# Layer A's value-gate projection: the first 1024 columns moved to the seven-product block GEMM, with scratch carved out of a shared tile

A Trainium2 kernel in Tile, reviewed for correctness before it was run.

## The reference

~~~python
import jax, jax.numpy as jnp
from jax import lax
import numpy as np
D_MODEL = 2048
BATCH = 1
SEQ = 256
DEPTH = 2
N_A = DEPTH // 2
N_B = DEPTH - N_A
MIX_W = D_MODEL
MEM_HEADS = 4
MEM_HEAD_DIM = 128
MEM_W = MEM_HEADS * MEM_HEAD_DIM
CHUNK = 128
G_HEADS = 12
G_DIM = 128
G_W = G_HEADS * G_DIM
MLA_HEADS = 12
NOPE_DIM = 128
ROPE_DIM = 64
V_DIM = 128
Q_RANK = 512
KV_RANK = 512
Q_BLOCK = 128
ROPE_THETA = 10000.0
D_FF = 5632
CONV_W = 3
EPS = 1e-6
kernel_name = "yoco_gmlp_mla_memxattn_convffn"
def rmsnorm(x, g):
    x32 = x.astype(jnp.float32)
    y = x32 * lax.rsqrt(jnp.mean(x32 * x32, axis=-1, keepdims=True) + EPS)
    return (y * g.astype(jnp.float32)).astype(x.dtype)
def rope_tables(positions, dtype):
    inv = 1.0 / (ROPE_THETA ** (jnp.arange(0, ROPE_DIM, 2, dtype=jnp.float32) / ROPE_DIM))
    ang = positions.astype(jnp.float32)[..., None] * inv
    return jnp.cos(ang).astype(dtype), jnp.sin(ang).astype(dtype)
def apply_rope(x, cos, sin):
    x1, x2 = jnp.split(x, 2, axis=-1)
    return jnp.concatenate([x1 * cos - x2 * sin, x2 * cos + x1 * sin], axis=-1)
def spatial_gating(z_u, z_v, g_v, w_sp, b_sp):
    B, S, _ = z_u.shape
    u = jax.nn.gelu(z_u, approximate=False)
    v = rmsnorm(jax.nn.gelu(z_v, approximate=False), g_v)
    vb = v.reshape(B, S // CHUNK, CHUNK, G_HEADS, G_DIM)
    w = w_sp * jnp.tril(jnp.ones((CHUNK, CHUNK), w_sp.dtype))
    sv = jnp.einsum('gts,bnsgc->bntgc', w, vb) + b_sp.T[None, None, :, :, None]
    return u * sv.reshape(B, S, G_W)
def mla_attention(q_lat, g_q_lat, w_uq, w_uk, w_uv, c_kv, k_rope, cos, sin):
    B, S, _ = q_lat.shape
    q = (rmsnorm(q_lat, g_q_lat) @ w_uq).reshape(B, S, MLA_HEADS, NOPE_DIM + ROPE_DIM)
    q_nope = q[..., :NOPE_DIM]
    q_rope = apply_rope(q[..., NOPE_DIM:], cos[:, :, None, :], sin[:, :, None, :])
    n_blk = S // Q_BLOCK
    scale = (NOPE_DIM + ROPE_DIM) ** -0.5
    k_pos = jnp.arange(S)
    def to_blocks(t):
        return jnp.moveaxis(t.reshape(B, n_blk, Q_BLOCK, *t.shape[2:]), 1, 0)
    def block(args):
        qn, qr, i = args
        qa = jnp.einsum('bqhn,rhn->bqhr', qn, w_uk)
        s = (jnp.einsum('bqhr,bkr->bhqk', qa, c_kv)
             + jnp.einsum('bqhp,bkp->bhqk', qr, k_rope)).astype(jnp.float32) * scale
        q_pos = i * Q_BLOCK + jnp.arange(Q_BLOCK)
        s = jnp.where(k_pos[None, :] <= q_pos[:, None], s, -jnp.inf)
        p = jax.nn.softmax(s, axis=-1).astype(c_kv.dtype)
        o_lat = jnp.einsum('bhqk,bkr->bqhr', p, c_kv)
        return jnp.einsum('bqhr,rhv->bqhv', o_lat, w_uv)
    o = lax.map(block, (to_blocks(q_nope), to_blocks(q_rope), jnp.arange(n_blk)))
    return jnp.moveaxis(o, 0, 1).reshape(B, S, MLA_HEADS * V_DIM)
def memory_attention(q_m, mem, g_mem, w_mem_kv):
    B, S, _ = q_m.shape
    M = mem.shape[1]
    q = q_m.reshape(B, S, MEM_HEADS, MEM_HEAD_DIM)
    kv = rmsnorm(mem, g_mem) @ w_mem_kv
    k = kv[..., :MEM_W].reshape(B, M, MEM_HEADS, MEM_HEAD_DIM)
    v = kv[..., MEM_W:].reshape(B, M, MEM_HEADS, MEM_HEAD_DIM)
    s = jnp.einsum('bshd,bmhd->bhsm', q, k).astype(jnp.float32) * (MEM_HEAD_DIM ** -0.5)
    p = jax.nn.softmax(s, axis=-1).astype(v.dtype)
    return jnp.einsum('bhsm,bmhd->bshd', p, v).reshape(B, S, MEM_W)
def conv_ffn(h, w_up, cw, cb, w_down):
    S = h.shape[1]
    a = h @ w_up
    ap = jnp.pad(a, ((0, 0), (CONV_W - 1, 0), (0, 0)))
    c = sum(ap[:, k:k + S] * cw[k] for k in range(CONV_W)) + cb
    gate, val = c[..., :D_FF], c[..., D_FF:]
    return (jax.nn.silu(gate) * val) @ w_down
def setup_inputs(seed: int = 0) -> dict:
    key = jax.random.key(seed)
    ks = jax.random.split(key, 26)
    def nrm(k, shape, scale):
        return jax.random.normal(k, shape, jnp.float32) * scale
    def gain(k, shape):
        return 1.0 + 0.05 * jax.random.normal(k, shape, jnp.float32)
    D = D_MODEL
    return {
        "x": nrm(ks[0], (BATCH, SEQ, D), 1.0),
        "mem": nrm(ks[1], (BATCH, 256, D), 1.0),
        "positions": (jnp.arange(SEQ, dtype=jnp.int32)[None, :]
                      + jax.random.randint(ks[2], (BATCH, 1), 0, 1024, dtype=jnp.int32)),
        "g_mix": gain(ks[3], (DEPTH, D)),
        "g_ffn": gain(ks[4], (DEPTH, D)),
        "g_final": gain(ks[5], (D,)),
        "w_in_a": nrm(ks[6], (N_A, D, 2 * G_W + MEM_W), D ** -0.5),
        "g_v": gain(ks[7], (N_A, G_W)),
        "w_sp": nrm(ks[8], (N_A, G_HEADS, CHUNK, CHUNK), CHUNK ** -0.5),
        "b_sp": 1.0 + 0.1 * jax.random.normal(ks[9], (N_A, G_HEADS, CHUNK), jnp.float32),
        "g_kv": gain(ks[10], (D,)),
        "w_kv_a": nrm(ks[11], (D, KV_RANK + ROPE_DIM), D ** -0.5),
        "g_kv_lat": gain(ks[12], (KV_RANK,)),
        "w_in_b": nrm(ks[13], (N_B, D, Q_RANK + MEM_W), D ** -0.5),
        "g_q_lat": gain(ks[14], (N_B, Q_RANK)),
        "w_uq": nrm(ks[15], (N_B, Q_RANK, MLA_HEADS * (NOPE_DIM + ROPE_DIM)), Q_RANK ** -0.5),
        "w_uk": nrm(ks[16], (N_B, KV_RANK, MLA_HEADS, NOPE_DIM), KV_RANK ** -0.5),
        "w_uv": nrm(ks[17], (N_B, KV_RANK, MLA_HEADS, V_DIM), KV_RANK ** -0.5),
        "g_mem": gain(ks[18], (DEPTH, D)),
        "w_mem_kv": nrm(ks[19], (DEPTH, D, 2 * MEM_W), D ** -0.5),
        "w_out": nrm(ks[20], (DEPTH, MIX_W, D), MIX_W ** -0.5),
        "w_ffn_up": nrm(ks[21], (DEPTH, D, 2 * D_FF), D ** -0.5),
        "conv_w": nrm(ks[22], (DEPTH, CONV_W, 2 * D_FF), CONV_W ** -0.5),
        "conv_b": nrm(ks[23], (DEPTH, 2 * D_FF), 0.01),
        "w_ffn_down": nrm(ks[24], (DEPTH, D_FF, D), D_FF ** -0.5),
    }
def reference(x, mem, positions, g_mix, g_ffn, g_final, w_in_a, g_v, w_sp, b_sp,
              g_kv, w_kv_a, g_kv_lat, w_in_b, g_q_lat, w_uq, w_uk, w_uv,
              g_mem, w_mem_kv, w_out, w_ffn_up, conv_w, conv_b, w_ffn_down):
    cos, sin = rope_tables(positions, x.dtype)
    c_kv = None
    k_rope = None
    for l in range(DEPTH):
        if l == N_A:
            kv = rmsnorm(x, g_kv) @ w_kv_a
            c_kv = rmsnorm(kv[..., :KV_RANK], g_kv_lat)
            k_rope = apply_rope(kv[..., KV_RANK:], cos, sin)
        h = rmsnorm(x, g_mix[l])
        if l < N_A:
            z = h @ w_in_a[l]
            main = spatial_gating(z[..., :G_W], z[..., G_W:2 * G_W], g_v[l], w_sp[l], b_sp[l])
            q_m = z[..., 2 * G_W:]
        else:
            j = l - N_A
            z = h @ w_in_b[j]
            main = mla_attention(z[..., :Q_RANK], g_q_lat[j], w_uq[j], w_uk[j], w_uv[j],
                                 c_kv, k_rope, cos, sin)
            q_m = z[..., Q_RANK:]
        mo = memory_attention(q_m, mem, g_mem[l], w_mem_kv[l])
        x = x + jnp.concatenate([main, mo], axis=-1) @ w_out[l]
        x = x + conv_ffn(rmsnorm(x, g_ffn[l]), w_ffn_up[l], conv_w[l], conv_b[l], w_ffn_down[l])
    return rmsnorm(x, g_final)
_drawn_inputs = setup_inputs
def setup_inputs(seed=0):
    import zlib
    import numpy as np
    out = dict(_drawn_inputs(seed))
    spreads = {}
    factors = {'g_v': 3.061,
     'g_kv': 5.241,
     'g_kv_lat': 5.228,
     'g_q_lat': 8.0,
     'g_mem': 8.0,
     'conv_b': 6.249}
    for name, (base, spread) in spreads.items():
        noise = np.random.default_rng([zlib.crc32(name.encode()), seed]).standard_normal(out[name].shape)
        drawn = base * np.exp(spread * noise) if base else spread * noise
        out[name] = __import__('jax').numpy.asarray(drawn.astype(out[name].dtype))
    for name, factor in factors.items():
        out[name] = (out[name] * factor).astype(out[name].dtype)
    return out
~~~

## The kernel before

This version passed the check below.

Parts that the change does not touch are left out, as marked.

~~~python
import math
from contextlib import ExitStack, nullcontext
import concourse.bass as bass
import concourse.tile as tile
from concourse import mybir
from concourse.masks import make_identity
F32 = mybir.dt.float32
F32R = mybir.dt.float32r
I32 = mybir.dt.int32
BF16 = mybir.dt.bfloat16
AF = mybir.ActivationFunctionType
ALU = mybir.AluOpType
AX = mybir.AxisListType
P = 128
D = 2048
S = 256
NB = D // P
GH = 12
GW = GH * 128
MH = 4
MW = 512
FF = 5632
FB = FF // P
QR = 512
KR = 512
ROPE = 64
HALF = ROPE // 2
THETA = 10000.0
EPS = 1e-6
FF_GROUPS = (4, 4, 3)
PLACE = 19
WARM = 7
SEVEN = (3, 5, 1)
BOTH = ((0, 1, 2, 3, 4, 6, 5, 7), (3, 5)), ((0, 1, 2, 4, 3, 6, 7, 5), (1, 3, 5))
FIRST = (((0, 1, 2, 3, 4, 5), (3,)),)
def exact_pieces(value, bits, count):
    pieces, rest = [], value
    for _ in range(count):
        e = math.floor(math.log2(rest)) if rest > 0 else 0
        q = 2.0 ** (e - bits + 1)
        p = math.floor(rest / q) * q
        pieces.append(p)
        rest -= p
        if rest <= 0:
            break
    return pieces
def two_pi_pieces(scale, bits, count):
    from fractions import Fraction
    digits = Fraction(
        "6.283185307179586476925286766559005768394338798750211641949889184615632812572417997256069650684234136"
    ) * Fraction(scale)
    out = []
    rest = digits
    for _ in range(count):
        e = 0
        while Fraction(2) ** (e + 1) <= rest:
            e += 1
        while Fraction(2) ** e > rest:
            e -= 1
        q = Fraction(2) ** (e - bits + 1)
        p = (rest // q) * q
        out.append(float(p))
        rest -= p
    return out
class Pending(list):
    def some(self):
        for f in self.pop(0) if self else ():
            f()
    def ask(self, steps, counts):
        for n in counts:
            self.append(steps[:n])
            steps = steps[n:]
        assert not steps
class Turn:
    def __init__(self, nc, p, small, n):
        self.nc, self.p, self.n = nc, p, n
        self.small = small.rearrange("p (b n c) -> p b n c", b=4, c=32)
    def squares(self, first, count):
        src = self.p[:, first * P : (first + count) * P].rearrange("p (n b c) -> p n b c", n=count, b=4)
        self.nc.vector.transpose(self.small[:, :, first : first + count, :].rearrange("p b n c -> p n b c"), src)
    def place(self, q, b):
        lanes = lambda i: slice(32 * i, 32 * i + 32)
        out = self.p[lanes(b)].rearrange("p (n q c) -> p n q c", n=self.n, q=4)[:, :, q, :]
        self.nc.sync.dma_start(out=out, in_=self.small[lanes(q), b])
    def places(self):
        return [lambda q=q, b=b: self.place(q, b) for q in range(4) for b in range(4)]
class Kernel:
    def __init__(self, ctx, tc, t, out):
        self.tc, self.nc, self.t, self.out = tc, tc.nc, t, out
        self.ctx = ctx
        self.n = 0
        self.pending = Pending()
        pool = lambda name, bufs=1, **k: ctx.enter_context(tc.tile_pool(name=name, bufs=bufs, **k))
        self.cp = pool("cp")
        self.wp = pool("wp")
        self.ap = pool("ap")
        self.ps = pool("ps", 8, space=bass.MemoryType.PSUM)
    def uid(self, s):
        self.n += 1
        return f"{s}_{self.n}"
    def psum(self, dt=F32):
        return self.ps.tile([P, 512], dt, tag="ps", name=self.uid("ps"))
    def tmp(self, pool, shape, tag, bufs=2, dt=F32):
        return pool.tile(shape, dt, tag=tag, name=self.uid(tag), bufs=bufs)
    def chunk(self, src, nk, ncol, gains=None, twice=False, place=PLACE):
        nc, n = self.nc, nk * ncol
        raw = self.wp.tile([P, 1024], F32, tag="raw", name=self.uid("raw"), bufs=4)
        hi = self.wp.tile([P, 1088], F32R, tag="whi", name=self.uid("whi"), bufs=4)
        lo = self.wp.tile([P, 1088], F32R, tag="wlo", name=self.uid("wlo"), bufs=4)
# ... lines 110 to 113 left out
        if twice:
            both = hi[:, : 2 * n].rearrange("p (k o c) -> p k o c", o=2, c=ncol)
            for k in range(nk):
                r, h = view(raw)[:, k, :], both[:, k, 0, :]
                nc.scalar.activation(h, r, AF.Copy, scale=gains[k])
                nc.vector.scalar_tensor_tensor(both[:, k, 1, :], r, gains[k], h.bitcast(F32), ALU.mult, ALU.subtract)
            return hi[:, : 2 * n].rearrange("p (k c) -> p k c", k=nk)
# ... lines 121 to 129 left out
    def both_halves(self, src, gain):
        nc = self.nc
        raw = self.wp.tile([P, 1024], F32, tag="raw", name=self.uid("raw"), bufs=4)
        hi = self.wp.tile([P, 1088], F32R, tag="whi", name=self.uid("whi"), bufs=4)
        lo = self.wp.tile([P, 1088], F32R, tag="wlo", name=self.uid("wlo"), bufs=4)
# ... lines 135 to 137 left out
        def load(o, engine=nc.sync, c=slice(0, 512)):
            engine.dma_start(out=raw[:, o, c], in_=src[:, o, c])
        def parts(o, c=slice(0, 512)):
            nc.scalar.activation(hi[:, o, c], raw[:, o, c], AF.Copy, scale=gain)
            nc.vector.scalar_tensor_tensor(lo[:, o, c], raw[:, o, c], gain, hi[:, o, c].bitcast(F32), ALU.mult, ALU.subtract)
        return load, parts, hi, lo
    def rows(self, w, c0, ncol):
        v = w.rearrange("(k p) c -> p k c", p=P)
        return lambda k, nk: v[:, k : k + nk, c0 : c0 + ncol]
    def mm_fm(self, jobs):
# ... lines 148 to 151 left out
        for acc, wh, wl, x, first, last in jobs:
            mm(acc, wl, x[:, :S], start=False, stop=last)
    def gemm_fm(self, src, kbs, nblk, rhs, evict, nk=2, gain=None, hooks={}):
        banks = [self.psum() for _ in range(nblk // 2)]
        accs = [bank[:, i * S : (i + 1) * S] for bank in banks for i in range(2)]
# ... lines 157 to 172 left out
        for b, bank in enumerate(banks):
            evict(2 * b, bank.rearrange("p (b s) -> p b s", b=2))
    def mm_tm(self, acc, x, tb, wh, wl, first, last):
        mm = self.nc.tensor.matmul
        xh, xl = x[:, tb * P : (tb + 1) * P], x[:, S + tb * P : S + (tb + 1) * P]
# ... lines 178 to 180 left out
    def gemm_tm(self, src, nkb, ncol, lhs, evict, nk=2, gain=None, hooks={}, late=0):
# ... lines 182 to 184 left out
        ET = mybir.EngineType
# ... lines 186 to 195 left out
        with order(ET.PE):
            for c in range(nch):
                g = None if gain is None else [gain(c * nk + i) for i in range(nk)]
                hi, lo = self.chunk(src(c * nk, nk), nk, ncol, g, place=0)
                half(c, 0, hi, lo)
                if late and c < nch - late:
                    for h in range(2):
                        columns(c, hi, lo, h)
                elif not late:
                    half(c, 1, hi, lo)
                else:
                    kept.append((c, hi, lo))
                for f in hooks.get(c, ()):
                    f()
            with order(ET.DVE, ET.Activation):
# ... lines 211 to 219 left out
    def raw_load(self, src):
        raw = self.wp.tile([P, 1024], F32, tag="raw", name=self.uid("raw"), bufs=4)
        self.nc.sync.dma_start(out=raw.rearrange("p (k c) -> p k c", k=2), in_=src)
        self.pending.some()
        return raw
    def weight_parts(self, raw):
        nc, n = self.nc, raw.shape[-1]
        hi, lo = (self.wp.tile([P, 1088], F32R, tag=tag, name=self.uid(tag), bufs=4)[:, :n] for tag in ("whi", "wlo"))
        nc.scalar.activation(hi, raw, AF.Copy)
        nc.vector.tensor_tensor(lo, raw, hi.bitcast(F32), ALU.subtract)
        view = lambda x: x.rearrange("p (k c) -> p k c", c=512)
        return view(hi), view(lo)
    def block_sums(self, pool, fp, hv):
        nc = self.nc
        sums = self.tmp(fp, [P, 2, S], "c", 3).rearrange("p a (b s) -> p (a b) s", b=2)
        a11, a21, a12, a22 = hv[:, 0, :P], hv[:, 0, P:], hv[:, 1, :P], hv[:, 1, P:]
        for i, (x, y, op) in enumerate(
            ((a21, a22, ALU.add), (sums[:, 0, :], a11, ALU.subtract), (a11, a21, ALU.subtract), (a12, sums[:, 1, :], ALU.subtract))
        ):
            nc.vector.tensor_tensor(sums[:, i, :], x, y, op)
        s7 = self.tmp(pool, [P, 2, 4, P], "s7", len(SEVEN), F32R)
        nc.scalar.activation(s7[:, 0], sums, AF.Copy)
        nc.vector.tensor_tensor(s7[:, 1], sums, s7[:, 0].bitcast(F32), ALU.subtract)
        return s7
    def three(self, acc, x, w, start=False, stop=False):
        mm = self.nc.tensor.matmul
        (xh, xl), (wh, wl) = x, w
        mm(acc, xh, wh, start=start, stop=False)
        mm(acc, xh, wl, start=False, stop=False)
        mm(acc, xl, wh, start=False, stop=stop)
    def gemm_seven(self, dn, passes, h, s7, total, fresh, pool, raw7):
        nc = self.nc
        sub = lambda o, a, b: nc.vector.tensor_tensor(o, a, b, ALU.subtract)
        add = lambda o, a, b: nc.vector.tensor_tensor(o, a, b, ALU.add)
        ET = mybir.EngineType
        steps = [(half, m) for half, (order, _) in enumerate(passes) for m in order]
        src = lambda i, c: self.rows(dn, (2 * steps[i][0] + c) * 512, 512)(2 * steps[i][1], 2)
        seven = lambda i: i < len(steps) and steps[i][1] in passes[steps[i][0]][1]
        begins, ends = ([passes[half][0][at] == m for half, m in steps] for at in (0, -1))
        heavy = [[i for i in range(len(steps)) if steps[i][0] == half and seven(i)] for half in range(len(passes))]
        blocks, early, ready = {}, {}, {}
        out, side = {}, {}
        def load(i):
            half, m = steps[i]
            if not seven(i):
                blocks[i] = [self.raw_load(src(i, c)) for c in range(2)]
                return
            raw = blocks[i] = raw7()
            row = lambda j: self.rows(dn, half * 1024, 1024)(2 * m + j, 1).rearrange("p k (c n) -> p (k c) n", c=2)
            nc.sync.dma_start(out=raw[:, 0:2, :], in_=row(0))
            for c in range(2):
                nc.sync.dma_start(out=raw[:, 3 - c, :], in_=row(1)[:, c, :])
        def differences(i):
            raw = blocks[i]
            early[i] = t13, t24 = [self.tmp(pool, [P, 4, S], "gate", 2).rearrange("p (a b) s -> p a (b s)", a=2) for _ in range(2)]
            def second():
                sub(t24[:, 0, :], raw[:, 2, :], t13[:, 0, :])
                sub(t24[:, 1, :], raw[:, 3, :], t24[:, 0, :])
            return [lambda: sub(t13, raw[:, 1:3, :], raw[:, 0:2, :]), second]
        def prepare(i, beside):
            raws = blocks.pop(i)
            if seven(i):
                flat = lambda x: x.rearrange("p a s -> p (a s)")
                raws = [raws[:, 0, :], flat(raws[:, 2:4, :])] + [flat(t) for t in early.pop(i)]
            ready[i] = []
            for w in raws:
                ready[i].append(self.weight_parts(w))
                if beside:
                    beside.pop(0)()
        def block(k, tb):
            return tuple(h[:, k, o + tb * P : o + tb * P + P] for o in (0, S))
        def products(i):
            half, m = steps[i]
            parts = ready.pop(i)
            pick = lambda w, j: (w[0][:, j, :], w[1][:, j, :])
            if begins[i]:
                for key in ((0, 0), (0, 1), (1, 0), (1, 1)):
                    out[key] = self.psum()
            if not seven(i):
                for c in range(2):
                    for tb in range(2):
                        corner = tb == c == 1 and seven(i + 1) and ends[i + 1]
                        for j in range(2):
                            first, last = begins[i] and j == 0, (ends[i] or corner) and j == 1
                            self.three(out[tb, c], block(2 * m + j, tb), pick(parts[c], j), first, last)
                return
            first, last = i == heavy[half][0], i == heavy[half][-1]
            if first:
                for key in (1, 5, 6, 7):
                    side[key] = self.psum()
            s = [(s7[m][:, 0, j, :], s7[m][:, 1, j, :]) for j in range(4)]
            b11, b2, t13, t24 = parts
            self.three(side[1], block(2 * m, 0), pick(b11, 0), first, last)
            self.three(out[0, 0], block(2 * m + 1, 0), pick(b2, 1), False, ends[i])
            self.three(out[0, 1], s[3], pick(b2, 0), False, ends[i])
            self.three(side[5], s[0], pick(t13, 0), first, last)
            self.three(side[7], s[2], pick(t13, 1), first, last)
            self.three(out[1, 0], block(2 * m + 1, 1), pick(t24, 1), False, ends[i])
            self.three(side[6], s[1], pick(t24, 0), first, last)
        def place(half, tb, c):
            c0 = (2 * half + c) * 512
            return total[:, tb, c0 : c0 + 512]
        def combined(half, p):
            to = {(tb, c): place(half, tb, c) for tb in range(2) for c in range(2)}
            direct = fresh and not ends[heavy[half][-1]]
            small = lambda tag: self.tmp(pool, [P, 2, S], tag, 2).rearrange("p a s -> p (a s)")
            t = {}
            def first():
                t[1] = to[0, 0] if direct else small("a")
                nc.scalar.activation(t[1], p[1], AF.Copy)
# ... lines 330 to 337 left out
            def corner():
                t[0] = to[1, 1] if direct else t[6]
                add(t[0], t[5], p[7])
            adds = [lambda k=k, at=at: add(to[at], to[at], t[k]) for k, at in ((1, (0, 0)), (5, (0, 1)), (7, (1, 0)), (0, (1, 1)))]
            return [first, row, column, corner], [] if direct else adds
        def collected(half, accs):
            order = ((0, 0), (0, 1), (1, 0), (1, 1))
            def one(at):
                o = place(half, *at)
                if fresh and ends[heavy[half][-1]]:
                    nc.scalar.activation(o, accs[at], AF.Copy)
                else:
                    add(o, o, accs[at])
            return [lambda at=at: one(at) for at in order]
        run = lambda fs: [f() for f in fs]
        now, outs, sums, rest = [], [], [], []
        with self.tc.manual_schedule(engines={ET.PE, ET.Activation, ET.DVE, ET.SP}):
            load(0)
            load(1)
            prepare(0, [])
            for i in range(len(steps)):
                half = steps[i][0]
                if i + 2 < len(steps):
                    load(i + 2)
                if i + 1 < len(steps):
                    beside = differences(i + 2) if seven(i + 2) else []
                    if outs:
                        beside, outs = outs, []
                    elif now:
                        beside, now = [lambda fs=now: run(fs)] + beside, []
                    prepare(i + 1, beside)
                    run(beside)
                    if half and i >= heavy[half][1]:
                        run(sums[:2])
                        sums = sums[2:]
                products(i)
                if i == heavy[half][-1]:
                    now, adds = combined(half, dict(side))
                    run(sums)
                    sums = adds
                if ends[i]:
                    outs = collected(half, dict(out))
            if seven(i):
                run([outs.pop(3), outs.pop(0)])
            rest = outs + now + sums
        return rest
    def scaled(self, out, acc, r):
        self.nc.vector.tensor_tensor(out, acc, r.rearrange("p (o s) -> p o s", o=1).to_broadcast([P, 2, S]), ALU.mult)
    def split(self, hl, x):
        nc = self.nc
        nc.scalar.activation(hl[:, :S], x, AF.Copy)
        nc.vector.tensor_tensor(hl[:, S:], x, hl[:, :S].bitcast(F32), ALU.subtract)
    def split_pair(self, hl, x):
        nc = self.nc
        nc.scalar.activation(hl[:, :, :S], x, AF.Copy)
        nc.vector.tensor_tensor(hl[:, :, S:], x, hl[:, :, :S].bitcast(F32), ALU.subtract)
    def split_gain(self, hl, x, g):
        nc = self.nc
        nc.scalar.activation(hl[:, :S], x, AF.Copy, scale=g)
        nc.vector.scalar_tensor_tensor(hl[:, S:], x, g, hl[:, :S].bitcast(F32), ALU.mult, ALU.subtract)
    def rstd(self, out, sums, n, pool, tag):
        nc = self.nc
        shape = list(out.shape)
        v = self.tmp(pool, shape, tag + "v", 1)
        r = self.tmp(pool, shape, tag + "r", 1)
        q = self.tmp(pool, shape, tag + "q", 1)
# ... lines 404 to 414 left out
    def constant_product(self, left, hl):
# ... lines 416 to 418 left out
        return acc
    def square_add(self, ssum, x, first, pool):
        nc = self.nc
        q = self.tmp(pool, [P, 2, S], "sq", 2)
# ... lines 423 to 428 left out
    def constants(self):
        nc, cp = self.nc, self.cp
        self.ones = cp.tile([P, P], F32, name="ones")
        nc.vector.memset(self.ones, 1.0)
        self.ones_r = cp.tile([P, P], F32R, name="ones_r")
        nc.vector.tensor_copy(self.ones_r, self.ones)
        self.kept_gains = cp.tile([P, NG], F32, name="gains")
# ... lines 436 to 439 left out
        self.cT = cp.tile([P, 2, 4, FB * 2], F32, name="cT")
# ... lines 441 to 443 left out
    def masks(self):
        nc, cp = self.nc, self.mb
        self.ident = cp.tile([P, P], F32, name="ident")
        make_identity(nc, self.ident)
        self.keep = cp.tile([P, P], F32, name="keep")
# ... lines 449 to 453 left out
        self.fold = cp.tile([P, P], F32R, name="fold")
        for h in range(2):
            nc.vector.tensor_tensor(self.fold[:, h * ROPE : (h + 1) * ROPE], i2[:, 0, :], i2[:, 1, :], ALU.add)
        self.mask = cp.tile([P, 3 * P], F32, name="mask")
# ... lines 458 to 463 left out
    def keep_gains(self):
        self.nc.vector.tensor_copy(self.kept_gains, self.gT)
        self.gT = self.kept_gains
    def gain(self, name, k):
        c = self.g[name] + k
        return self.gT[:, c : c + 1]
    def rope_tables(self, la):
        nc, t, cp = self.nc, self.t, self.cp
        pi = la.tile([P, S], I32, name="pos_i")
        nc.sync.dma_start(out=pi, in_=t["positions"].rearrange("(o s) -> o s", o=1).to_broadcast([P, S]))
        rows = la.tile([P, 96], F32, name="rope_rows")
# ... lines 475 to 479 left out
        turned = la.tile([P, 96], F32, name="rope_turned")
        nc.vector.transpose(turned, rows)
        inv = la.tile([P, 1], F32, name="inv")
# ... lines 483 to 501 left out
        self.cosT = self.mb.tile([P, S], F32, name="cosT")
        self.sinT = self.mb.tile([P, S], F32, name="sinT")
        nc.vector.tensor_scalar(self.cosT, k, -2.0, 1.0, ALU.mult, ALU.add)
        nc.vector.tensor_scalar(self.sinT, sn, sign, None, ALU.mult)
    def squares(self, total, x, h, pool):
        nc = self.nc
        x = x[:, 4 * h : 4 * h + 4, :]
# ... lines 509 to 513 left out
        nc.vector.tensor_tensor(total, total, sq, ALU.add)
    def both_sums(self, total, pool):
        nc = self.nc
        ssum = self.tmp(pool, [P, S], "ssum0", 2)
# ... lines 518 to 522 left out
        return acc
    def column_rstd(self, acc, rt, pool, one_pass):
        self.rstd(rt, acc[:, S : S + 2], D, self.cp, "rt")
        if not one_pass:
# ... lines 527 to 545 left out
    def start(self):
        nc, t, tc = self.nc, self.t, self.tc
        self.x = self.ap.tile([P, NB, S], F32, name="xT")
        self.xhl = self.operand_blocks()
        mhl = self.ap.tile([P, NB, 512], F32R, tag="big", name=self.uid("memhl"))
        self.kT = [self.mk.tile([P, MH, 2 * S], F32R, name="kT0"), self.mb.tile([P, MH, S], F32, name="kT1")]
        self.mv = [pool.tile([P, 2, MW], F32, name=self.uid("mv")) for pool in (self.mk, self.mb)]
        self.rt = self.cp.tile([P, 2], F32, name="rt0")
        self.rb = self.tmp(self.cp, [P, S], "rbc", 2)
        with tc.tile_pool(name="st", bufs=1) as st:
            self.gp = st
            first = st.tile([P, NG + NB * S], F32, name="memT")
            self.gT = first[:, :NG]
            mT = first[:, NG:].rearrange("p (k s) -> p k s", k=NB)
            mrt = st.tile([P, 2], F32, name="mrt")
            mrb = st.tile([P, S], F32, name="mrb")
            mparts = st.tile([P, 4, S], F32, name="mparts")
            xparts = st.tile([P, 4, S], F32, name="xparts")
# ... lines 564 to 574 left out
            kept = {}
            def ask(name, parts):
                kept[name] = self.both_sums(parts, st)
            def columns(name, rt):
                kept[name + "d"] = self.column_rstd(kept[name], rt, st, name == "m")
            def rows(name, rb):
                self.row_rstd(rb, kept[name + "d"], name == "m")
            k0 = {}
# ... lines 583 to 664 left out
            self.gemm_tm(self.rows(w[1], 0, MW), NB, MW, m, lambda tb, acc: ev(1, tb, acc), gain=g, hooks=hooks[1])
    def memory_scores(self, l, h, q, pool, p):
        nc = self.nc
        acc = self.psum()
# ... lines 669 to 698 left out
    def operand_blocks(self):
        parts = [self.ap.tile([P, NB // 2, 512], F32R, tag=f"xhl{i}", name=self.uid("xhl")) for i in range(2)]
        return lambda k, n: parts[k // 8][:, k % 8 : k % 8 + n, :]
    def new_hl(self):
        self.xhl = self.operand_blocks()
        self.ssum = self.tmp(self.cp, [P, S], "ssum", 2)
    def next_operand(self, j, gain):
        x = self.x[:, j : j + 2, :]
        if gain is None:
# ... lines 708 to 711 left out
        self.square_add(self.ssum, x, j == 0, self.mb)
    def w_out(self, l, hl, order, hooks={}):
        self.new_hl()
        def group(g):
# ... lines 716 to 721 left out
    def ffn(self, l, sums, total, fresh, raw7, after=None, hooks={}, tokens=None):
# ... lines 723 to 727 left out
        with self.tc.tile_pool(name=self.uid("ff"), bufs=1) as fp:
            g0, rest = 0, []
            for part, ng in enumerate(FF_GROUPS):
                last = part == len(FF_GROUPS) - 1
                s7 = {}
                h = self.ap.tile([P, NB, 512], F32R, tag="big", name=self.uid("h"))
                def conv(b, acc):
# ... lines 735 to 737 left out
                    for i in range(2):
                        w = lambda j: self.cT[:, l, j, b + i : b + i + 1]
                        nc.scalar.activation(c[:, i, :], a[:, i, :], AF.Identity, scale=w(2), bias=w(3))
                        for j in (1, 0):
                            o = c[:, i, 2 - j :]
                            nc.vector.scalar_tensor_tensor(o, a[:, i, : S - 2 + j], w(j), o, ALU.mult, ALU.add)
                    return c
                for g in range(g0, g0 + ng):
                    gate = self.tmp(fp, [P, 4, S], "gate", 2)
                    def eg(b, acc):
                        c = conv(4 * g + b, acc)
                        nc.scalar.activation(gate[:, b : b + 2, :], c, AF.Silu)
                    def ev(b, acc):
                        c = conv(FB + 4 * g + b, acc)
                        hv = self.tmp(fp, [P, 2, S], "hv", 2)
                        nc.vector.tensor_tensor(hv, gate[:, b : b + 2, :], c, ALU.mult)
                        j = 4 * (g - g0) + b
                        self.split_pair(h[:, j : j + 2, :], hv)
                        if j // 2 in (SEVEN if not last else () if l == 0 else FIRST[0][1]):
                            s7[j // 2] = self.block_sums(sums, fp, hv)
                    ks = list(range(NB))
                    pinned = self.tc.manual_schedule(engines={mybir.EngineType.SP}) if fresh and last else nullcontext()
                    extra = [dict(hooks.get((g, i), {})) for i in range(2)]
                    for c in range(len(rest) // 2):
                        extra[0][c] = rest[2 * c : 2 * c + 2] + extra[0].get(c, [])
                    rest = []
                    with pinned:
                        self.gemm_fm(self.rows(up, g * 512, 512), ks, 4, lambda k: xhl(k, 1)[:, 0, :], eg, hooks=first if g == 0 else extra[0])
                        self.gemm_fm(self.rows(up, FF + g * 512, 512), ks, 4, lambda k: xhl(k, 1)[:, 0, :], ev, hooks=extra[1])
                if last and l == 0:
                    self.new_hl()
                dn = down[g0 * 512 : (g0 + ng) * 512]
                if not last:
                    rest = self.gemm_seven(dn, BOTH, h, s7, total, fresh and part == 0, fp, raw7)
                    g0 += ng
                    continue
                if tokens is not None:
                    for f in self.gemm_seven(dn, FIRST, h, s7, total, False, fp, raw7):
                        f()
                    for j in range(2):
                        for tb in range(2):
                            tokens(j, tb, None, last)
                for j in range(0 if tokens is None else 2, 4):
                    src = self.rows(dn, j * 512, 512)
                    if tokens is not None:
                        self.gemm_tm(
                            src, 4 * ng, 512, lambda k: h[:, k, :], lambda tb, acc: tokens(j, tb, acc, last), late=3 if last and j == 3 else 0
                        )
                        continue
                    def ed(b, acc):
                        self.add_residual(4 * j + b, acc)
                        if last:
                            after(4 * j + b)
                    self.gemm_fm(src, list(range(4 * ng)), 4, lambda k: h[:, k, :], ed)
                g0 += ng
    def layer_a(self):
        nc, t, tc = self.nc, self.t, self.tc
        w, xhl, rt, rb = t["w_in_a"][0], self.xhl, self.rt, self.rb
        x = lambda k: xhl(k, 1)[:, 0, :]
        ks = list(range(NB))
        with ExitStack() as ctx:
            la = ctx.enter_context(tc.tile_pool(name="la", bufs=1))
            vn = la.tile([P, 2, GW], F32, name="vn")
            vs = la.tile([P, 2, 3], F32, name="vs")
            zhooks = ({2: [lambda: self.rope_tables(la)]}, {}, {})
            for c in range(3):
                def evz(tb, acc):
                    cols = slice(c * 512, (c + 1) * 512)
                    nc.scalar.activation(vn[:, tb, cols], acc, AF.Gelu, scale=rt[:, tb : tb + 1])
                    nc.scalar.activation(acc, vn[:, tb, cols], AF.Square, accum_out=vs[:, tb, c : c + 1])
                self.gemm_tm(self.rows(w, GW + c * 512, 512), NB, 512, x, evz, hooks=zhooks[c])
            vt = la.tile([P, 2], F32, name="vt")
            vr = la.tile([P, 2], F32, name="vr")
            nc.vector.tensor_reduce(vt, vs, AX.X, ALU.add)
            self.rstd(vr, vt, GW, self.cp, "rt")
            for tb in range(2):
                nc.vector.tensor_scalar(vn[:, tb, :], vn[:, tb, :], vr[:, tb : tb + 1], None, ALU.mult)
            qm = la.tile([P, MH, 2 * S], F32R, name="qm")
            wT, bb = (self.tmp(la, [P, MH * 512], tag, 1)[:, :GW].rearrange("p (g t) -> p g t", g=GH) for tag in ("turned", "square"))
            def spatial_weights():
                nc.sync.dma_start(out=bb, in_=t["b_sp"][0].rearrange("(o g) t -> o g t", o=1).to_broadcast([P, GH, P]))
                nc.sync.dma_start(out=wT, in_=t["w_sp"])
                for g in range(0, GH, 4):
                    mask = self.keep.rearrange("p (o t) -> p o t", o=1).to_broadcast([P, 4, P])
                    nc.vector.tensor_tensor(wT[:, g : g + 4, :], wT[:, g : g + 4, :], mask, ALU.mult)
            def gates(g0):
                for g in range(g0, g0 + 3):
                    acc = self.psum()
                    cols = slice(g * P, (g + 1) * P)
                    for n in range(2):
                        nc.tensor.matmul(acc[:, n * P : (n + 1) * P], vn[:, n, cols], wT[:, g, :], start=True, stop=True)
                    for n in range(2):
                        nc.vector.scalar_tensor_tensor(
                            vn[:, n, cols], acc[:, n * P : (n + 1) * P], self.gain("g_v", g), bb[:, g, :], ALU.mult, ALU.add
                        )
            def eq(b, acc):
                q = self.tmp(la, [P, 2, S], "u", 2)
                self.scaled(q, acc, rb)
                self.split_pair(qm[:, b : b + 2, :], q)
            hooks = {1: [spatial_weights], **{4 + i: [lambda i=i: gates(3 * i)] for i in range(4)}}
            self.gemm_fm(self.rows(w, 2 * GW, MW), ks, MH, x, eq, hooks=hooks)
            hl = self.ap.tile([P, NB, 512], F32R, tag="big", name=self.uid("mainhl"))
            pm, small = (self.tmp(la, [P, MH * 512], tag, 1) for tag in ("turned", "square"))
            turned = Turn(nc, pm, small, 4 * MH)
            def scores(h):
                view = pm[:, 512 * h : 512 * (h + 1)].rearrange("p (m a c) -> p a m c", m=2, a=2)
                self.memory_scores(0, h, qm[:, h, :], la, view)
            def out(h):
                self.memory_out(0, h, pm[:, 512 * h : 512 * (h + 1)], hl)
            each = lambda f, *hs: [lambda h=h: f(h) for h in hs]
            mhooks = {2: each(scores, 0, 1), 4: each(scores, 2, 3) + [lambda: turned.squares(0, 8)]}, {0: [lambda: turned.squares(8, 8)]}, {5: each(out, *range(MH))}
            for c in range(3):
                def eu(b, acc):
                    g = 4 * c + b
                    u = self.tmp(la, [P, 2, S], "u", 2)
                    self.scaled(u, acc, rb)
                    nc.scalar.activation(u, u, AF.Gelu)
                    u4 = u.rearrange("p g (n t) -> p g n t", n=2)
                    v4 = vn[:, :, g * P : (g + 2) * P].rearrange("p n (g t) -> p g n t", g=2)
                    nc.vector.tensor_tensor(u4, u4, v4, ALU.mult)
                    self.split_pair(hl[:, g : g + 2, :], u)
                if c == 1:
                    self.pending.ask(turned.places(), [0] * 6 + [2] * 8)
                with tc.manual_schedule(engines={mybir.EngineType.SP}) if c else nullcontext():
                    self.gemm_fm(self.rows(w, c * 512, 512), ks, 4, x, eu, hooks=mhooks[c])
            self.w_out(0, hl, [12, 13, 14, 15] + list(range(12)))
    def layer_b(self):
# ... lines 865 to 867 left out
        w, wkv = t["w_in_b"][0], t["w_kv_a"]
        gm = lambda k: self.gain("g_mix", NB + k)
        gk = lambda k: self.gain("g_kv", k)
        ks = list(range(NB))
        x = lambda k: xhl(k, 1)[:, 0, :]
        mm, tt = nc.tensor.matmul, nc.vector.tensor_tensor
        with tc.tile_pool(name="lb", bufs=1) as lb:
            ctx = ExitStack()
            qhl = lb.tile([P, 4, 512], F32R, name="qhl")
            chl = lb.tile([P, 4, 512], F32R, name="chl")
            krs = lb.tile([P, 2, S], F32R, name="krs")
            qm = lb.tile([P, MH, S], F32, name="qm1")
            lt = ctx.enter_context(tc.tile_pool(name="lt", bufs=1))
            def latent(name):
                lat = lt.tile([P, 4, S], F32, name=name)
                sums = lt.tile([P, S], F32, name=name + "s")
                def evict(b, acc):
                    self.scaled(lat[:, b : b + 2, :], acc, rb)
                    self.square_add(sums, lat[:, b : b + 2, :], b == 0, self.mb)
                def finish(dst, n, gain):
                    r = self.tmp(lt, [P, S], "lr", 2)
                    self.rstd_bc(r, sums, n)
# ... lines 890 to 905 left out
            kr = lt.tile([P, S], F32, name="kr")
            krhl = lt.tile([P, 2 * S], F32R, name="krhl")
# ... lines 908 to 923 left out
            hl = self.ap.tile([P, NB, 512], F32R, tag="big", name=self.uid("mainhl"))
            scratch = self.ap.tile([P, NB * 256], F32, tag="xhl0", name="scratch")
            v = scratch[:, :GW]
            values_hl = self.ap.tile([P, NB * 256], F32R, tag="xhl1", name="values_hl")
# ... lines 928 to 940 left out
            lp = ctx.enter_context(tc.tile_pool(name="lp", bufs=1))
            wuq = t["w_uq"][0]
            wuk = t["w_uk"][0].rearrange("r h n -> r (h n)")
            HD = 128 + ROPE
# ... lines 945 to 965 left out
            def keys(pr):
# ... lines 967 to 969 left out
                self.gemm_fm(self.rows(wuk, pr * 256, 256), list(range(4)), 2, lambda k: chl[:, k, :], ev, nk=4)
            def scores(h):
                pr, j = divmod(h, 2)
                sc = self.psum()
# ... lines 974 to 1016 left out
            memory = Turn(nc, pm, lp.tile([P, MH * 512], F32, name="small"), 4 * MH)
# ... lines 1018 to 1044 left out
    def first_ffn(self):
        nc, tc = self.nc, self.tc
        with tc.tile_pool(name="sums", bufs=1) as sp:
            total = sp.tile([P, 2, D], F32, name="total")
# ... lines 1049 to 1077 left out
    def run(self):
        nc, tc, t = self.nc, self.tc, self.t
        self.constants()
        with tc.tile_pool(name="mb", bufs=1) as self.mb:
            with tc.tile_pool(name="mk", bufs=1) as self.mk:
                ET = mybir.EngineType
# ... lines 1084 to 1088 left out
        with tc.tile_pool(name="fin", bufs=1) as fin, tc.tile_pool(name="sums", bufs=1) as sums_pool:
            xt = fin.tile([P, 2, D], F32, name="xt")
            sums = fin.tile([P, 2, 5], F32, name="fsums")
            r = fin.tile([P, 2], F32, name="froot")
            half = fin.tile([P, 1], F32, name="fexp")
# ... lines 1094 to 1108 left out
            one = lambda x, tb: x[:, tb : tb + 1]
            def add(tb, c, acc, n, last, scaled=True):
                o = xt[:, tb, c]
                if acc is not None:
# ... lines 1113 to 1123 left out
            def both(tb, c):
                y = xt[:, tb, c]
                nc.vector.scalar_tensor_tensor(y, y, one(r, tb), gb[0][:, c], ALU.mult, ALU.mult)
            def scale(tb, c):
                y = xt[:, tb, c]
                nc.vector.tensor_scalar(y, y, one(r, tb), None, ALU.mult)
# ... lines 1130 to 1132 left out
            def store(engine, tb, c):
                engine.dma_start(out=self.out[0, tb * P : (tb + 1) * P, c], in_=xt[:, tb, c])
            def tokens(j, part, acc, last):
                c0 = j * 512
                if not (last and j == 3):
# ... lines 1138 to 1166 left out
INV_FREQ = [float(1.0 / (THETA ** (2.0 * i / ROPE))) for i in range(HALF)]
GAINS = (("g_mem", 32), ("g_mix", 32), ("g_ffn", 32), ("g_kv", 16), ("g_v", 12), ("g_kv_lat", 4), ("g_q_lat", 4))
NG = -(-sum(n for _, n in GAINS) // 16) * 16
_INS = ["g_final", "w_in_a", "b_sp", "w_kv_a", "w_in_b", "w_uq", "w_uk", "w_uv", "w_mem_kv", "w_out", "w_ffn_up", "w_ffn_down"]
# ... lines 1171 to 1191 left out
def kernel(**inputs):
# ... lines 1193 to 1196 left out
    for name, a in laid_out(inputs).items():
        arrays[f"in_{name}"] = a
        t[name] = nc.dram_tensor(f"in_{name}", a.shape, mybir.dt.from_np(a.dtype), kind="ExternalInput").ap()
    out = nc.dram_tensor("out_y", (1, S, D), F32, kind="ExternalOutput").ap()
# ... lines 1201 to 1205 left out
~~~

## The change

The first two 512-column blocks of layer A's value-gate projection now go through `gemm_seven`, so that two of the eight K pairs (`GATE`) use seven block products instead of eight. A small `Parts` allocator carves the scratch out of the idle `big` and `turned` slots, and `work` forms the operand sums in between the steps. The closing additions and the GELUs of those columns are spread as hooks over the ordinary GEMM for the third column block. The rotary tables move to a later hook.

~~~diff
--- before.py
+++ after.py
@@ -32,8 +32,9 @@
 WARM = 7
 SEVEN = (3, 5, 1)
 BOTH = ((0, 1, 2, 3, 4, 6, 5, 7), (3, 5)), ((0, 1, 2, 4, 3, 6, 7, 5), (1, 3, 5))
 FIRST = (((0, 1, 2, 3, 4, 5), (3,)),)
+GATE = (((0, 1, 2, 3, 4, 6, 5, 7), (3, 5)),)
 def exact_pieces(value, bits, count):
     pieces, rest = [], value
     for _ in range(count):
         e = math.floor(math.log2(rest)) if rest > 0 else 0
@@ -83,8 +84,22 @@
         out = self.p[lanes(b)].rearrange("p (n q c) -> p n q c", n=self.n, q=4)[:, :, q, :]
         self.nc.sync.dma_start(out=out, in_=self.small[lanes(q), b])
     def places(self):
         return [lambda q=q, b=b: self.place(q, b) for q in range(4) for b in range(4)]
+class Parts:
+    def __init__(self, whole):
+        self.whole, self.used, self.at, self.turns = whole, 0, {}, {}
+    def tile(self, shape, dt, tag, name, bufs):
+        n = math.prod(shape[1:])
+        if tag not in self.at:
+            self.at[tag], self.turns[tag] = self.used, 0
+            self.used += n * bufs
+            assert self.used <= self.whole.shape[1]
+        first = self.at[tag] + self.turns[tag] % bufs * n
+        self.turns[tag] += 1
+        part = self.whole[:, first : first + n]
+        names = "abcd"[: len(shape) - 1]
+        return part.rearrange(f"p ({' '.join(names)}) -> p {' '.join(names)}", **dict(zip(names, shape[1:])))
 class Kernel:
     def __init__(self, ctx, tc, t, out):
         self.tc, self.nc, self.t, self.out = tc, tc.nc, t, out
         self.ctx = ctx
@@ -228,17 +243,17 @@
         nc.scalar.activation(hi, raw, AF.Copy)
         nc.vector.tensor_tensor(lo, raw, hi.bitcast(F32), ALU.subtract)
         view = lambda x: x.rearrange("p (k c) -> p k c", c=512)
         return view(hi), view(lo)
-    def block_sums(self, pool, fp, hv):
+    def block_sums(self, pool, fp, hv, bufs=(len(SEVEN), 3)):
         nc = self.nc
-        sums = self.tmp(fp, [P, 2, S], "c", 3).rearrange("p a (b s) -> p (a b) s", b=2)
+        sums = self.tmp(fp, [P, 2, S], "c", bufs[1]).rearrange("p a (b s) -> p (a b) s", b=2)
         a11, a21, a12, a22 = hv[:, 0, :P], hv[:, 0, P:], hv[:, 1, :P], hv[:, 1, P:]
         for i, (x, y, op) in enumerate(
             ((a21, a22, ALU.add), (sums[:, 0, :], a11, ALU.subtract), (a11, a21, ALU.subtract), (a12, sums[:, 1, :], ALU.subtract))
         ):
             nc.vector.tensor_tensor(sums[:, i, :], x, y, op)
-        s7 = self.tmp(pool, [P, 2, 4, P], "s7", len(SEVEN), F32R)
+        s7 = self.tmp(pool, [P, 2, 4, P], "s7", bufs[0], F32R)
         nc.scalar.activation(s7[:, 0], sums, AF.Copy)
         nc.vector.tensor_tensor(s7[:, 1], sums, s7[:, 0].bitcast(F32), ALU.subtract)
         return s7
     def three(self, acc, x, w, start=False, stop=False):
@@ -246,9 +261,9 @@
         (xh, xl), (wh, wl) = x, w
         mm(acc, xh, wh, start=start, stop=False)
         mm(acc, xh, wl, start=False, stop=False)
         mm(acc, xl, wh, start=False, stop=stop)
-    def gemm_seven(self, dn, passes, h, s7, total, fresh, pool, raw7):
+    def gemm_seven(self, dn, passes, h, s7, total, fresh, pool, raw7, work={}):
         nc = self.nc
         sub = lambda o, a, b: nc.vector.tensor_tensor(o, a, b, ALU.subtract)
         add = lambda o, a, b: nc.vector.tensor_tensor(o, a, b, ALU.add)
         ET = mybir.EngineType
@@ -286,9 +301,9 @@
                 ready[i].append(self.weight_parts(w))
                 if beside:
                     beside.pop(0)()
         def block(k, tb):
-            return tuple(h[:, k, o + tb * P : o + tb * P + P] for o in (0, S))
+            return tuple(h(k)[:, o + tb * P : o + tb * P + P] for o in (0, S))
         def products(i):
             half, m = steps[i]
             parts = ready.pop(i)
             pick = lambda w, j: (w[0][:, j, :], w[1][:, j, :])
@@ -366,8 +381,9 @@
                     elif now:
                         beside, now = [lambda fs=now: run(fs)] + beside, []
                     prepare(i + 1, beside)
                     run(beside)
+                    run(work.get(i, []))
                     if half and i >= heavy[half][1]:
                         run(sums[:2])
                         sums = sums[2:]
                 products(i)
@@ -767,13 +783,13 @@
                 if last and l == 0:
                     self.new_hl()
                 dn = down[g0 * 512 : (g0 + ng) * 512]
                 if not last:
-                    rest = self.gemm_seven(dn, BOTH, h, s7, total, fresh and part == 0, fp, raw7)
+                    rest = self.gemm_seven(dn, BOTH, lambda k: h[:, k, :], s7, total, fresh and part == 0, fp, raw7)
                     g0 += ng
                     continue
                 if tokens is not None:
-                    for f in self.gemm_seven(dn, FIRST, h, s7, total, False, fp, raw7):
+                    for f in self.gemm_seven(dn, FIRST, lambda k: h[:, k, :], s7, total, False, fp, raw7):
                         f()
                     for j in range(2):
                         for tb in range(2):
                             tokens(j, tb, None, last)
@@ -798,15 +814,27 @@
         with ExitStack() as ctx:
             la = ctx.enter_context(tc.tile_pool(name="la", bufs=1))
             vn = la.tile([P, 2, GW], F32, name="vn")
             vs = la.tile([P, 2, 3], F32, name="vs")
-            zhooks = ({2: [lambda: self.rope_tables(la)]}, {}, {})
-            for c in range(3):
-                def evz(tb, acc):
-                    cols = slice(c * 512, (c + 1) * 512)
-                    nc.scalar.activation(vn[:, tb, cols], acc, AF.Gelu, scale=rt[:, tb : tb + 1])
-                    nc.scalar.activation(acc, vn[:, tb, cols], AF.Square, accum_out=vs[:, tb, c : c + 1])
-                self.gemm_tm(self.rows(w, GW + c * 512, 512), NB, 512, x, evz, hooks=zhooks[c])
+            call = lambda f, *a: lambda: f(*a)
+            whole = self.ap.tile([P, NB * 512], F32, tag="big", name="gate_parts")
+            parts, sums = Parts(whole), Parts(self.tmp(la, [P, MH * 512], "turned", 1, F32R))
+            s7 = {}
+            def gate_sums(m):
+                v = self.tmp(parts, [P, 2, S], "v", 1)
+                for i in range(2):
+                    nc.scalar.activation(v[:, i, :], self.x[:, 2 * m + i, :], AF.Copy, scale=self.gain("g_mix", 2 * m + i))
+                s7[m] = self.block_sums(sums, parts, v, (2, 1))
+            def gelu(tb, c, acc=None):
+                o = vn[:, tb, c * 512 : (c + 1) * 512]
+                nc.scalar.activation(o, o if acc is None else acc, AF.Gelu, scale=rt[:, tb : tb + 1])
+                acc = self.psum() if acc is None else acc
+                nc.scalar.activation(acc, o, AF.Square, accum_out=vs[:, tb, c : c + 1])
+            work = {0: [call(gate_sums, GATE[0][1][0])], 3: [call(gate_sums, GATE[0][1][1])]}
+            rest = self.gemm_seven(w[:, GW : GW + 1024], GATE, x, s7, vn, True, parts, lambda: self.tmp(parts, [P, 4, 512], "raw7", 1), work)
+            rest += [call(gelu, tb, c) for c in range(2) for tb in range(2)]
+            zhooks = {i: rest[2 * i : 2 * i + 2] for i in range(4)}
+            self.gemm_tm(self.rows(w, GW + 1024, 512), NB, 512, x, lambda tb, acc: gelu(tb, 2, acc), hooks=zhooks)
             vt = la.tile([P, 2], F32, name="vt")
             vr = la.tile([P, 2], F32, name="vr")
             nc.vector.tensor_reduce(vt, vs, AX.X, ALU.add)
             self.rstd(vr, vt, GW, self.cp, "rt")
@@ -844,9 +872,9 @@
                 self.memory_scores(0, h, qm[:, h, :], la, view)
             def out(h):
                 self.memory_out(0, h, pm[:, 512 * h : 512 * (h + 1)], hl)
             each = lambda f, *hs: [lambda h=h: f(h) for h in hs]
-            mhooks = {2: each(scores, 0, 1), 4: each(scores, 2, 3) + [lambda: turned.squares(0, 8)]}, {0: [lambda: turned.squares(8, 8)]}, {5: each(out, *range(MH))}
+            mhooks = {2: each(scores, 0, 1) + [lambda: self.rope_tables(la)], 4: each(scores, 2, 3) + [lambda: turned.squares(0, 8)]}, {0: [lambda: turned.squares(8, 8)]}, {5: each(out, *range(MH))}
             for c in range(3):
                 def eu(b, acc):
                     g = 4 * c + b
                     u = self.tmp(la, [P, 2, S], "u", 2)
~~~

## The check

The check is the build for the chip, then a run in the instruction-level simulator with its race detector on. The run must end, and the outputs must be finite and agree with the reference within bounds. The ways it can end:

A. it passes
B. a data race: two accesses to the same memory (SBUF, PSUM or DRAM) that nothing orders, a PSUM bank conflict among them
C. a semaphore race: a wait that different increments can meet, or an increment or clear that is not ordered with a wait and can change what the wait sees
D. deadlock or hang: instructions wait on each other for ever, whether the build finds the cycle, the simulator stops, or the run times out
E. NaN or inf turns up in an output or on the way
F. wrong values: finite, but they differ from the reference by more than the check allows
G. a read of memory that was never written or still holds another tile's data, or an access out of bounds
H. the build refuses the kernel: no space, an operand or instruction that the hardware rules do not allow, or a check of the builder such as low-precision accumulation
I. the chip stops the program with an error

## The review, before the run

**Scratch.** The `sums` Parts holds `s7`: 1024 elements times 2 buffers is 2048, exactly `MH * 512`. The `parts` Parts needs `v` 512, `c` 512, `raw7` 2048 and `gate` 2048. That is 5120 of 8192, leaving 3072 for the `small` tags. Every piece is a slice of one real tile, so Tile orders reuse by overlap. The turn counters alternate correctly for `gate` and `s7`.

**Slots.** `whole` follows `memhl` and precedes `mainhl` in the `big` slot. `turned` then goes to `wT` and `pm`. Each earlier user finishes before the next one's first write, so no cycle appears.

**Operands.** `block` now calls `h(k)`. For layer A that is `xhl(k, 1)[:, 0, :]`, 512 wide with hi then lo, as before. `gate_sums` scales `self.x` by `g_mix`, which fits an `xhl` that already carries the gain. That split is in lines not shown, but no GEMM here passes a gain. `gate_sums` for m=3 runs at i=0 and for m=5 at i=3, before `products(3)` and `products(6)`.

**PSUM.** Four `out` banks plus four `side` banks make 8 of 8. The next GEMM's accumulators wait for the hooked additions, which run on DVE and ScalarE. No engine has its order pinned there, so this should drain.

**The tail of `gemm_seven`.** This deserves the least trust.
- `GATE` has one pass, with order `(0, 1, 2, 3, 4, 6, 5, 7)` and heavy set `(3, 5)`. So `heavy[0]` is `[3, 6]`, and step 7 is an ordinary step that ends the pass.
- `direct = fresh and not ends[heavy[half][-1]]` is True, because `ends[6]` is False. The combined closures therefore initialise `vn` themselves (`t[1] = to[0, 0]`, `t[0] = to[1, 1]`), and `adds` is empty.
- `collected` takes its else branch, `add(o, o, accs[at])`, which needs `vn` already written.
- After `products(6)`, `now` holds `[first, row, column, corner]`. The only place that runs it is under `if i + 1 < len(steps)`. At i=7 that reads 8 < 8, so it is skipped.
- After `products(7)`, `outs` gets four adds. `seven(7)` is False, so nothing is popped.
- `rest = outs + now + sums` puts the four adds before the four initialisers.

The old callers escape this. With `BOTH`, step 7 is followed by the second pass, so `now` runs while step 8 is prepared. The second pass ends on a heavy step, where `collected`, if `fresh`, copies instead of adding. `FIRST` has its heavy step at i=3, with later preparations to flush `now`.

In the new call the first hook therefore reads `vn[:, 0, 0:512]`, which nothing has written. `la` opens after `st` has closed, so those bytes probably still belong to an earlier tile, a read the simulator refuses. If they are fresh they hold NaN. The later `first` would then overwrite the sum and lose the `out` products.

**The hook count confirms the mismatch.** `rest` has 4 + 4 entries, then 4 GELUs, making 12. `zhooks = {i: rest[2 * i : 2 * i + 2] for i in range(4)}` takes only 8. The four `gelu` calls for c=0,1 never run, so `vs[:, :, 0:2]` stays unwritten. `nc.vector.tensor_reduce(vt, vs, AX.X, ALU.add)` then reads it. The author evidently counted on `now` being empty.

Two independent reads of unwritten memory remain, and no line closes either. The simulator should stop on the `vn` read. A NaN report is the nearest alternative.

Chances: A 2%, B 2%, C 1%, D 4%, E 13%, F 4%, G 69%, H 4%, I 1%.
Forecast: G

## The result

The version read memory that it had not written, or went out of bounds.

~~~text
RuntimeError: Attempt to read data for sbuf tensor vn_1093 (id: 143) accessed memory that's potentially conflicting with
  - memT_102 (line 573, 
~~~

## The repair

A later version passed the same check. Against the failing version:

~~~diff
--- before.py
+++ after.py
@@ -368,19 +368,22 @@
         now, outs, sums, rest = [], [], [], []
         with self.tc.manual_schedule(engines={ET.PE, ET.Activation, ET.DVE, ET.SP}):
             load(0)
             load(1)
             prepare(0, [])
             for i in range(len(steps)):
                 half = steps[i][0]
                 if i + 2 < len(steps):
                     load(i + 2)
-                if i + 1 < len(steps):
+                if i + 1 == len(steps):
+                    run(now)
+                    now = []
+                else:
                     beside = differences(i + 2) if seven(i + 2) else []
                     if outs:
                         beside, outs = outs, []
                     elif now:
                         beside, now = [lambda fs=now: run(fs)] + beside, []
                     prepare(i + 1, beside)
                     run(beside)
                     run(work.get(i, []))
                     if half and i >= heavy[half][1]:
~~~

## Why

**The fault.** The new call exposes a case that the end of `gemm_seven` did not handle: a pass that is the last one, starts from a fresh total, and ends on an ordinary step directly after its last heavy step.

`GATE` has one pass with order `(0, 1, 2, 3, 4, 6, 5, 7)` and heavy pairs `(3, 5)`. The heavy steps are therefore i=3 and i=6, and the pass ends at i=7 on pair 7.

1. After `products(6)`, `combined` is called. `direct = fresh and not ends[heavy[half][-1]]` is True, so its four closures `[first, row, column, corner]` must give `vn` its first values, and `adds` is empty. They are stored in `now`.
2. At i=7 the only code that would run `now` stands under `if i + 1 < len(steps):`, which is 8 < 8. It is skipped.
3. After `products(7)`, `outs = collected(...)`. `ends[6]` is False, so each closure takes the else branch, `add(o, o, accs[at])`, and reads `vn`.
4. `seven(7)` is False, so nothing is popped. `rest = outs + now + sums` is four reading adds, then the four closures that should have initialised `vn`.

`zhooks` puts `rest[0:2]` on chunk 0 of the GEMM for the third column block. The adds into `vn` at `(0, 0)` and `(0, 1)` are thus issued before any write to `vn`. `gelu(tb, 2, acc)` writes `vn` only in columns 1024 and up, and only at eviction.

The message fits. It reports a read of `vn_1093` in bytes that potentially conflict with `memT_102`. `memT` is a tile of the pool `st`, which `start` opens with a `with`, and `la` is opened later in `layer_a`.

The same leftover upsets the hook count. `rest` has 4 + 4 entries and gains 4 GELUs, 12 in all, while `range(4)` with two entries each takes 8. The GELUs of columns 0 to 1023 are never called, and `vs[:, :, 0:2]` is never written before `tensor_reduce` reads it.

The earlier callers did not meet this. With `BOTH`, the first pass's `now` is set at i=6 and runs at i=7, because a second pass follows. The second pass ends on a heavy step, where no direct start is taken. With `FIRST`, `now` is set at i=3 and runs at i=4.

**The repair.** The lines `if i + 1 == len(steps):`, `run(now)` and `now = []` run the four closures at i=7, before `products(7)`, and empty the list. This is a cure. The initial values are in `vn` before the adds that accumulate onto them, and `rest` shrinks to four adds. With four GELUs that makes 8, exactly what `zhooks` holds, so `vs` is filled as well.

The `else:` keeps the old body for all other steps. For `BOTH` and `FIRST`, `now` is already empty at the last step, so nothing changes there.

`Parts`, `gate_sums`, the `work` argument, `h(k)` in `block` and the move of `rope_tables` are untouched by the repair and have no part in the fault. The later version passed with them as they were.

**Not settled.** The printed message is cut off and names no instruction. That the refused read is one of the four adds follows from the code. The bodies of `row` and `column` are not printed, so their direct writes are inferred from the keys of `adds`. Whether the unwritten `vs` would have been refused in its own right is not run.

## On a chip

By the code, yes: the adds would read whatever the earlier tile left. The late closures would then overwrite `vn` and lose the products held in `out`, the GELUs of the first 1024 columns would not run, and `vs` would feed stale sums into `rstd`, so the output would be wrong with nothing in the code to report it. No chip run is shown.

## The review in hindsight

The review was right in cause and letter. The deciding step was tracing `now` to its only consumer with the real length: "At i=7 that reads 8 < 8, so it is skipped". Reading `rest = outs + now + sums` in list order then put the readers ahead of the initialisers. Comparing `BOTH` and `FIRST` showed why the same routine had passed before.

One statement is loose: "Two independent reads of unwritten memory remain". Each read is a fault by itself, but the dropped GELUs are not independent in cause of the `vn` read. Both come from the four closures left in `now`: 4 + 4 + 4 is 12 hooks, and without them 4 + 4 is 8, which fits `range(4)` exactly. The review's own count, and its remark that `now` was expected to be empty, already pointed to a single root, and the repair removes both with one change.

## What to carry to other kernels

When a shared pipelined routine gets a new schedule, trace its deferred-work lists through the last trip, where the guard for "there is a next step" no longer holds. Check which closure writes a buffer first and which ones accumulate onto it, in the order in which the returned list will run. Then count the returned closures against the slots that consume them, because a fixed `range` silently drops the surplus, and a surplus can reveal work that should already have run.
